# A change to a kernel

A Trainium2 kernel in Tile for eight cores. Each change is traced through the code before it is run; then its result is given, and at the end why.

## The inputs

From the reference program:

~~~python
D_MODEL = 1024
BATCH = 1
SEQ = 128
DEPTH = 2
DEC_BATCH = 1
DEC_SEQ = 1024
PAST_LEN = 128
GRID_W = 64
N_MIXERS = 2
N_FNET = (DEPTH + 1) // 2
N_HGRN = DEPTH // 2
FNET_GROUPS = 4
FNET_GROUP_DIM = D_MODEL // FNET_GROUPS
HGRN_EXPAND = 128
HGRN_HEADS = D_MODEL // HGRN_EXPAND
HGRN_DK = HGRN_EXPAND
HGRN_DV = D_MODEL // HGRN_HEADS
CHUNK = 32
D_FF = 4 * D_MODEL
N_MOD = 6
EPS = 1e-6
POS_BASE = 10000.0
kernel_name = "hybrid_fnet_hgrn2_diffusion_step"
_drawn_inputs = setup_float32
def setup_float32(seed: int = 0) -> dict:
    key = jax.random.key(0)
    ks = jax.random.split(key, 20)
    f32 = jnp.float32
    nrm = lambda k, s, sc: jax.random.normal(k, s, f32) * sc
    return {
        "x_prompt": nrm(ks[0], (BATCH, SEQ, D_MODEL), 1.0),
        "x_sample": nrm(ks[1], (DEC_BATCH, DEC_SEQ, D_MODEL), 1.0),
        "state_hgrn": nrm(ks[2], (DEC_BATCH, N_HGRN, 2, HGRN_HEADS, HGRN_DK, HGRN_DV), 0.5),
        "c": nrm(ks[3], (DEC_BATCH, D_MODEL), 1.0),
        "c_ctx": nrm(ks[4], (D_MODEL,), 1.0),
        "ada_w": nrm(ks[5], (DEPTH, D_MODEL, N_MOD * D_MODEL), 0.5 * D_MODEL ** -0.5),
        "ada_b": nrm(ks[6], (DEPTH, N_MOD * D_MODEL), 0.02),
        "norm_mix": 1.0 + nrm(ks[7], (DEPTH, D_MODEL), 0.05),
        "norm_mlp": 1.0 + nrm(ks[8], (DEPTH, D_MODEL), 0.05),
        "fnet_wo": nrm(ks[9], (N_FNET, D_MODEL, D_MODEL), D_MODEL ** -0.5),
        "hgrn_w_in": nrm(ks[10], (N_HGRN, D_MODEL, 5 * D_MODEL), D_MODEL ** -0.5),
        "hgrn_lb": nrm(ks[11], (2, DEPTH, D_MODEL), 1.0),
        "hgrn_norm": 1.0 + nrm(ks[12], (N_HGRN, HGRN_DV), 0.05),
        "hgrn_wo": nrm(ks[13], (N_HGRN, D_MODEL, D_MODEL), D_MODEL ** -0.5),
        "mlp_w1": nrm(ks[14], (DEPTH, D_MODEL, D_FF), D_MODEL ** -0.5),
        "mlp_w2": nrm(ks[15], (DEPTH, D_FF, D_MODEL), D_FF ** -0.5),
        "norm_final": 1.0 + nrm(ks[16], (D_MODEL,), 0.05),
    }
def setup_float32(seed=0):
    import zlib
    import numpy as np
    out = dict(_drawn_inputs(seed))
    spreads = {}
    factors = {'state_hgrn': 8.0, 'hgrn_norm': 7.179}
    for name, (base, spread) in spreads.items():
        noise = np.random.default_rng([zlib.crc32(name.encode()), seed]).standard_normal(out[name].shape)
        drawn = base * np.exp(spread * noise) if base else spread * noise
        out[name] = __import__('jax').numpy.asarray(drawn.astype(out[name].dtype))
    for name, factor in factors.items():
        out[name] = (out[name] * factor).astype(out[name].dtype)
    return out
def setup_inputs():
    return {k: jnp.asarray(v).astype(jnp.bfloat16) for k, v in setup_float32(0).items()}
~~~

## The kernel

This version passes the check below. Parts that the changes do not touch are left out, as marked.

~~~python
import math
import numpy as np
import ml_dtypes
import concourse.bass as bass
from concourse import mybir
BF = mybir.dt.bfloat16
F32 = mybir.dt.float32
AF = mybir.ActivationFunctionType
OP = mybir.AluOpType
G8 = [list(range(8))]
D = 1024
EPS = 1e-6
NT = 144
# ... lines 14 to 25 left out
def _consts():
    l2 = np.arange(128)[:, None]
    m2 = np.arange(128)[None, :]
    T = np.zeros((128, 8, 3, 128))
# ... lines 30 to 38 left out
    C = np.cos(ang).reshape(2, 128, 256).transpose(1, 0, 2)
    S = -np.sin(ang).reshape(2, 128, 256).transpose(1, 0, 2)
    CD = np.stack([C, S], axis=2)
    n_tok, d, GW = 1024, 1024, 64
    rows = n_tok // GW
# ... lines 44 to 62 left out
    cm = np.concatenate([np.eye(128), np.full((128, 128), 1 / 1024), np.full((128, 128), 1 / 128), mf, mb], 1)
    return dict(T=_bf(T), CD=_bf(CD), posO=_bf(posO), posC=_bf(posC), sel=_bf(sel), flag=flag, cm=_bf(cm))
# ... lines 65 to 68 left out
HALF = {"A": (0, 64, ((0, 64, 0),)), "B": (64, 144, ((64, 128, 0), (128, 144, 1))), "F": (0, 144, ((0, 128, 0), (128, 144, 1)))}
R = 8
N = 1152
FDO = {1: 432, 2: 540, 3: 612}
FXO = {4: 648, 8: 684, 12: 756}
class Kernel:
    def __init__(self, tc, ins, outs):
        self.tc, self.ins, self.outs = tc, ins, outs
        nc = self.nc = tc.nc
        self.I = {k: nc.inline_tensor(v, name="cst_" + k) for k, v in _consts().items()}
        self.pid = nc.sync.partition_id()
        self.sync, self.vec, self.act, self.gp, self.pe = nc.sync, nc.vector, nc.scalar, nc.gpsimd, nc.tensor
        self.uid = 0
    def ps(self, tag, dt=F32):
        self.uid += 1
# ... lines 84 to 94 stand in the diff
            self.dep(ins, self.ld[-2])
        self.ld.append(ins)
        self.chunks[i] = v
    def consumed(self, i):
        if self.hold is not None:
            self.hold.append(i + R)
        else:
            self.load(i + R)
    def bcast(self, pairs, outs_, waits=True):
        tc = self.tc
        with tc.collective(replica_groups=G8, shared_outs=outs_, sems=len(pairs)) as cc:
            incs = []
            for n, grp in enumerate(pairs):
                inc = 0
                for dst, src, kind, pat in grp:
                    inc += cc.remote_dma_broadcast_einops(dst, src, remote_sem=cc.sems[n], **{kind: pat})
                incs.append(inc)
# ... lines 112 to 123 stand in the diff
        pst = self.ps("psn")
        ps = pst[:, 0:32 * n].rearrange("p (t c) -> p t c", c=2)
        for t in range(16 * n):
            i, j, q = t // 16, (t % 16) // 4, t % 4
            self.pe.matmul(ps[:, t, :], lhsT=recv[:, j, i, q * 128:(q + 1) * 128], rhs=self.sel[:], start=True, stop=True)
        modT, vec, gT = self.modT[l], self.vec, self.gT
        vec.tensor_copy(modT[:, 16 * i0:16 * (i0 + n), :], ps)
        if i0 == 0:
            for p in range(2):
                vec.scalar_tensor_tensor(out=self.Am[l][:, :, p], in0=modT[:, 8:16, p], scalar=1.0, in1=gT[:, :, l], op0=OP.add, op1=OP.mult)
        if i0 + n == 3:
            for p in range(2):
                vec.scalar_tensor_tensor(out=self.Af[l][:, :, p], in0=modT[:, 32:40, p], scalar=1.0, in1=gT[:, :, 2 + l], op0=OP.add, op1=OP.mult)
    def stat_mm(self, psn, half, c):
        lo, hi, _ = HALF[half]
        self.pe.matmul(psn[:, 0:hi - lo], lhsT=self.ones1k, rhs=self.sqT[:, c, lo:hi], start=(c == 0), stop=(c == 7), skip_group_check=True)
    def resid_sq(self, acc, half, l, g0, c):
        lo, hi, pieces = HALF[half]
        for a, b, p in pieces:
            self.vec.scalar_tensor_tensor(out=self.xT[:, c, a:b], in0=acc[:, a - lo:b - lo], scalar=self.modT[l][:, g0 + c, p:p + 1], in1=self.xT[:, c, a:b], op0=OP.mult, op1=OP.add)
        self.act.activation(out=self.sqT[:, c, lo:hi], in_=self.xT[:, c, lo:hi], func=AF.Square)
    def rstd(self, psn, half):
        lo, hi, _ = HALF[half]
        self.act.activation(out=self.rr[:, lo:hi], in_=psn[:, 0:hi - lo], func=AF.Ln, bias=self.epst[:])
        self.act.activation(out=self.rr[:, lo:hi], in_=self.rr[:, lo:hi], func=AF.Exp, scale=-0.5)
    def apply_mod(self, half, A, l, sh0, dst):
# ... lines 150 to 163 stand in the diff
            acc = self.ps("acc")
            for k in range(8):
                self.pe.matmul(acc[:, 0:NT], lhsT=self.chunks[w0 + k // 4][:, k % 4, c * 128:(c + 1) * 128], rhs=rhs_of(k), start=(k == 0), stop=(k == 7))
            if c:
                self.stat_mm(psn, "F", c - 1)
            self.resid_sq(acc, "F", l, 16, c)
        self.stat_mm(psn, "F", 7)
# ... lines 171 to 181 stand in the diff
            pst = self.ps("psh")
            ps = pst[:, 0:3 * NT].rearrange("p (a t) -> p a t", a=3)
            for jj in range(n):
                j = j0 + jj
                for k in range(8):
                    pe.matmul(ps[:, jj, :], lhsT=self.chunks[w0 + j // 4][:, k, (j % 4) * 128:(j % 4 + 1) * 128], rhs=hT[:, k, :], start=(k == 0), stop=(k == 7))
                if j % 4 == 3:
                    self.consumed(w0 + j // 4)
            r = self.pp.tile([128, 3, NT], BF, name="relu", tag="relu", bufs=2)
            act.activation(out=r[:, 0:n, :], in_=ps[:, 0:n, :], func=AF.Relu)
            vec.tensor_tensor(out=hid[:, j0:j0 + n, :], in0=r[:, 0:n, :], in1=r[:, 0:n, :], op=OP.mult)
# ... lines 193 to 216 stand in the diff
            with tc.sbuf_pool(name="wpool", bufs=1) as self.wp:
                self.setup()
# ... lines 219 to 225 stand in the diff
        w1src = lambda l, i: (8, ins["mlp_w1"][l, :, i * 512:(i + 1) * 512].rearrange("(k p) c -> p k c", p=128))
        w2src = lambda l, i: (16, ins["mlp_w2"][l, (i % 2) * 2048:(i % 2 + 1) * 2048, (i // 2) * 256:(i // 2 + 1) * 256].rearrange("(k p) c -> p k c", p=128))
        wosrc = lambda a, i: (4, a[0, i * 512:(i + 1) * 512, :].rearrange("(k p) c -> p k c", p=128))
        self.srcs, self.chunks, self.ld, self.hold = [], {}, [], None
        for l, a in ((0, ins["fnet_wo"]), (1, ins["hgrn_wo"])):
            self.srcs += [wosrc(a, i) for i in range(2)] + [w1src(l, i) for i in range(8)] + [w2src(l, i) for i in range(8)]
        T = lambda shape, dt, name: pp.tile(shape, dt, name=name)
        self.cm = cm = T([128, 5, 128], BF, "cm")
# ... lines 234 to 239 left out
        self.ident, self.ones1k, self.ones128, self.mask_f, self.mask_b = (cm[:, i, :] for i in range(5))
        self.epst = T([128, 1], F32, "epst")
# ... lines 242 to 244 left out
        self.xT = T([128, 8, NT], F32, "xT")
        self.modT = [T([128, 48, 2], F32, f"modT{l}") for l in range(2)]
        self.gT = T([128, 8, 5], F32, "gT")
        self.Am = [T([128, 8, 2], F32, f"Am{l}") for l in range(2)]
        self.Af = [T([128, 8, 2], F32, f"Af{l}") for l in range(2)]
        self.hT = T([128, 8 * NT], BF, "hT")
        self.u = T([128, 8 * NT], BF, "u")
        self.rr = T([128, NT], F32, "rr")
        self.sqT = T([128, 8, NT], BF, "sqT")
        self.hid = T([128, 32, NT], BF, "hid")
    def fnet(self):
        tc, nc, ins, I, pid = self.tc, self.nc, self.ins, self.I, self.pid
        sync, act, vec, gp, pe = self.sync, self.act, self.vec, self.gp, self.pe
        ident = self.ident
        with tc.sbuf_pool(name="fnet", bufs=1) as fp:
# ... lines 260 to 264 left out
            Tt = fp.tile([128, 8, 384], BF, name="T")
            CD = fp.tile([128, 2, 2, 256], BF, name="CD")
            adw = [fp.tile([128, 2048], BF, name=f"adw{i}") for i in range(3)]
            recv = fp.tile([17, 4, 3, 512], BF, name="recv")
            rows = fp.tile([128, 3, 512], BF, name="rows")
# ... lines 270 to 277 left out
            sync.dma_start(out=posC[:], in_=I["posC"][bass.ds(pid, 1), :, :, :].rearrange("a p k t -> p (a k) t"))
            gp.dma_start(out=self.rowsg[0:2, :], in_=ins["norm_mix"][:, :])
            gp.dma_start(out=self.rowsg[2:4, :], in_=ins["norm_mlp"][:, :])
            gp.dma_start(out=self.rowsg[4:5, :], in_=ins["norm_final"][:].rearrange("(a f) -> a f", a=1))
            gp.dma_start(out=self.sel[:], in_=I["sel"][:, :])
# ... lines 283 to 299 stand in the diff
            xs = fp.tile([128, D], BF, name="xs")
            vec.tensor_tensor(out=xs[:], in0=xo[:], in1=posO[:], op=OP.add)
            ssq = fp.tile([128, 2], F32, name="ssq")
            vec.memset(ssq[:], 1.0)
            junk = fp.tile([128, D], BF, name="junk")
            act.activation(out=junk[:], in_=xs[:], func=AF.Square, accum_out=ssq[:, 0:1])
# ... lines 306 to 312 stand in the diff
            xcs = fp.tile([128, 8, 128], BF, name="xcs")
            vec.tensor_tensor(out=xcs[:], in0=xc[:, 0:8, :], in1=posC[:], op=OP.add)
            pst = self.ps("psh", BF)
            pst2 = self.ps("psh", BF)
# ... lines 317 to 319 left out
            psg = self.ps("psn")
# ... lines 321 to 329 left out
            tt = lambda o, a, b, op: vec.tensor_tensor(out=o, in0=a, in1=b, op=op)
# ... lines 331 to 347 left out
            Z = fp.tile([128, 8, 2, NT], BF, name="Z")
            Zr = fp.tile([128, 8, 2, NT], BF, name="Zr")
            for n_ev, m1 in enumerate((8, 2, 6, 0, 4, 1, 7, 3, 5)):
                pz = self.ps(("psh", "acc")[n_ev % 2])
                if m1 == 8:
                    pe.matmul(pz[:, 0:256], lhsT=xn[:, 8, :], rhs=Tt[:, 0, 0:256], start=True, stop=True)
                    dst = Z[:, :, :, 128:NT]
                else:
                    conj = m1 in (1, 2, 5)
                    a0, b0 = (128, 0) if conj else (0, 128)
                    two = m1 in im
                    pe.matmul(pz[:, 0:256], lhsT=re[m1], rhs=Tt[:, m1, a0:a0 + 256], start=True, stop=not two)
                    if two:
                        pe.matmul(pz[:, 0:256], lhsT=im[m1], rhs=Tt[:, m1, b0:b0 + 256], start=False, stop=True)
# ... lines 362 to 368 stand in the diff
            AF0 = fp.tile([128, 8, 2], F32, name="AF0")
            dc = fp.tile([128, 8, 2], F32, name="dc")
            for p, (L, nrm) in enumerate(((1024, 1 / 512.0), (128, 1 / math.sqrt(128 * 256.0)))):
                vec.tensor_scalar(out=AF0[:, :, p], in0=self.Am[0][:, :, p], scalar1=nrm, scalar2=None, op0=OP.mult)
# ... lines 373 to 384 stand in the diff
                    i = 0
                    for kb in range(2):
# ... lines 387 to 393 stand in the diff
        sync, act, vec, gp, pe = self.sync, self.act, self.vec, self.gp, self.pe
        hp, ident = self.hp, self.ident
        sig = [hp.tile([128, N], F32, name=f"sig{d}") for d in range(2)]
        kk = [hp.tile([128, N], BF, name=f"kk{d}") for d in range(2)]
        Bc = [hp.tile([128, N + 1], F32, name=f"B{d}") for d in range(2)]
        qs = hp.tile([128, N], BF, name="qs")
        sg = hp.tile([128, N], BF, name="sg")
        v = hp.tile([128, 9, 128], BF, name="v")
        S0 = hp.tile([128, 2, 128], BF, name="S0")
        stf = hp.tile([128, 2, 128], BF, name="stf")
        lbc = hp.tile([128, 5], F32, name="lbc")
# ... lines 405 to 414 stand in the diff
        def scan_set(pool, d):
            t = {n: pool.tile([128, N], BF, name=f"{n}{d}") for n in ("Qb", "Q32", "Q128", "K128")}
            t["K4"] = pool.tile([128, 36, 160], BF, name=f"K4{d}")
            t["KX"] = pool.tile([128, 9, 4, 128], BF, name=f"KX{d}")
            return t
        ss = [scan_set(hp, 0), None]
        gp.memset(ss[0]["K4"][:], 0.0)
        gp.memset(ss[0]["KX"][:], 0.0)
        hpp_ctx = tc.sbuf_pool(name="hgp", bufs=1, reuse_waits="tile")
# ... lines 424 to 431 left out
        def mod1_load(p):
            a = hp.tile([128, 2048], BF, name=f"adw1_{p}", tag="adw1")
            r = hp.tile([17, 4, 1, 512], BF, name=f"recv1_{p}", tag="recv1")
            sync.dma_start(out=a[:], in_=ins["ada_w"][1, :, p * 2048:(p + 1) * 2048])
            sync.dma_start(out=r[16:17, :, :, :], in_=ins["ada_b"][1:2, p * 2048:(p + 1) * 2048].rearrange("a (i j f) -> a j i f", i=1, j=4))
            return a, r
        def mod1_rows(p, ar):
            rows = hp.tile([128, 1, 512], BF, name=f"rows1_{p}", tag="rows1")
            self.mod_rows(1, lambda i, j: ar[0][:, j * 512:(j + 1) * 512], rows)
            self.bcast([self.mod_pairs(ar[1], rows)], [ar[1][:]])
        def after_w1():
            self.mod_rows(1, lambda i, j: adw1[:, j * 512:(j + 1) * 512], rows1)
            self.bcast([self.mod_pairs(recv1, rows1)], [recv1[:]])
            for s in (1, 2, 0, 4, 3):
# ... lines 446 to 464 stand in the diff
        ar1 = mod1_load(1)
        for i in held:
            self.load(i)
        act.preload_act_table_set("silu_and_others")
        th, hb, hbn, bf = (small[:, i, :] for i in range(4))
        lv = lbc[:, 0:4].rearrange("p (d e) -> p d e", e=2)
        vec.tensor_tensor(out=th, in0=lv[:, :, 1], in1=lv[:, :, 0], op=OP.subtract)
        act.activation(out=th, in_=th, func=AF.Tanh, scale=0.5)
        vec.tensor_scalar(out=hb, in0=th, scalar1=-0.25, scalar2=0.25, op0=OP.mult, op1=OP.add)
        vec.tensor_scalar(out=hbn, in0=th, scalar1=0.25, scalar2=-0.25, op0=OP.mult, op1=OP.add)
        vec.tensor_scalar(out=bf, in0=th, scalar1=0.5, scalar2=0.5, op0=OP.mult, op1=OP.add)
        vec.tensor_scalar(out=bf, in0=bf, scalar1=FLOOR, scalar2=None, op0=OP.max)
        vec.tensor_tensor(out=bf, in0=bf, in1=hb, op=OP.add)
        vT = hp.tile([128, 9, 128], BF, name="vT", tag="kT")[:].rearrange("p a b -> p (a b)")
        dsts = {3: (vT, AF.Copy, 1.0), 0: (qs, AF.Silu, 1.0), 4: (sg, AF.Silu, 1.0), 1: (sig[0], AF.Tanh, 0.5), 2: (sig[1], AF.Tanh, 0.5)}
        def proj_mm(s, c):
            ps = self.ps("psh")
# ... lines 482 to 486 left out
        def proj_ev(s, c, ps):
            dst, fn, sc = dsts[s]
# ... lines 489 to 514 left out
        def factors(d):
# ... lines 516 to 545 left out
            else:
                sub(FQ, e32b, midv)
                sub(FS, bc(qb, 9, 16), mid16)
                sub(FK, mid16, bc(kb, 9, 16))
# ... lines 550 to 559 stand in the diff
            fw = d == 0
            t = ss[d]
            K4, KX = t["K4"], t["KX"]
            diag = K4[:].rearrange("p m (j y) -> p m j y", y=40)[:, :, :, 0:8]
            diagn = K4[:].rearrange("p (n m) y -> p n (m y)", n=9).rearrange("p n (j y) -> p n j y", y=40)[:, :, :, 0:8]
# ... lines 565 to 574 stand in the diff
                dst = K4[:, :, o0:o0 + 40 * n].rearrange("p m (j y) -> p m j y", y=40)[:, :, :, 0:8]
                src = diag[:, :, 0:n, :] if fw else diag[:, :, dl:4, :]
                ops.append(lambda dst=dst, src=src, dl=dl, n=n: mul(p42(dst), p42(src), fac(FDO[dl], 36, n)))
            for i in range(3):
                w = 4 * (i + 1)
                if fw:
                    dst, src = KX[:, :, i + 1, 0:8 * w], diagn[:, :, 0:w, :]
                else:
                    dst, src = KX[:, :, 2 - i, 128 - 8 * w:128], diagn[:, :, 16 - w:16, :]
                dst = dst.rearrange("p n (j u) -> p n j u", u=8)
                ops.append(lambda dst=dst, src=src, w=w: mul(p42(dst), p42(src), fac(FXO[w], 9, w)))
# ... lines 586 to 592 stand in the diff
        for d in range(2):
            prep1b(d)
            factors(d)
        for s in (0, 4):
            proj(s, "B")
# ... lines 598 to 602 left out
        for g in range(3):
            pst = self.ps("psh", BF)
# ... lines 605 to 609 left out
        po = [self.ps("acc") for _ in range(3)]
        with tc.sbuf_pool(name="hgs", bufs=1, reuse_waits="tile") as hs:
            ss[1] = scan_set(hs, 1)
            K4, KX = ss[1]["K4"], ss[1]["KX"]
            for j in range(3):
# ... lines 615 to 664 stand in the diff
        pe, act, vec = self.pe, self.act, self.vec
# ... lines 666 to 699 stand in the diff
                pe.matmul(ps[:, o + 32 * i:o + 32 * i + 32], lhsT=t["KX"][:, n, i, :], rhs=t["Q32"][:, n * 128 + 32 * i:n * 128 + 32 * i + 32], start=(n == tiles[0] and i == 0), stop=False, skip_group_check=True)
        for n in tiles:
            o = (n - n0) * 128
            for b in range(4):
# ... lines 704 to 711 stand in the diff
                pe.matmul(po[:, o:o + 128], lhsT=t["Sb"][:, n, :], rhs=t["Q128"][:, n * 128:(n + 1) * 128], start=(d == 0 and n == tiles[0]), stop=False, skip_group_check=True)
# ... lines 713 to 736 stand in the diff
            sync.dma_start(out=o1[0:64], in_=yall[0:64])
# ... lines 738 to 741 stand in the diff
~~~

## The check

Each version is built for the chip and then run in the instruction-level simulator with its race detector on. The run must end, and the outputs must be finite and agree with the reference within bounds. A version can fail by a data race, a semaphore race, a deadlock, NaN or inf, wrong values, a read of memory that it has not written, or a refusal by the build. The simulator fills memory that was never written with NaN and refuses most reads of bytes that still belong to an earlier tile. Tile gives a tile its slot at its first write; tiles of one tag take their slots in the order in which the code first writes them, while other ready work may be reordered; a deadlock over slots is found when the kernel is built. The race detector takes semaphore waits and drains, with what follows from them, as order. Queue order serves between TensorE's matmuls and transposes, except in the row-tile case below; on another engine it does not order a compute instruction's write after an earlier compute instruction's read, whatever the distance. It also counts as data races, when nothing orders them, two engines on one PSUM bank and 32-partition quadrant, reads included; two matmuls from different row tiles of one tiling mode into one bank and quadrant; and two Pool instructions in which different Q7 cores both read or both write the same 16 partitions, the cores being counted from each operand's start partition. A wait on an engine's compute instruction covers its earlier compute instructions. Most reads of SBUF or PSUM bytes last written under another tensor's name are refused, padding included.

## Change 1, to the kernel above

~~~diff
--- before.py
+++ after.py
@@ -84,11 +84,11 @@
         return self.psp.tile([128, 512 if dt == F32 else 1024], dt, name=f"ps{self.uid}", tag=tag, bufs={"acc": 3, "psh": 3, "psn": 2}[tag])
     def dep(self, a, b):
         self.tc.add_manual_dep(a.ins, b.ins.name, mybir.DependencyInfo(mybir.DependencyClass.Sync, mybir.DependencyReason.DATA), reason="order loads")
-    def load(self, i):
-        if i >= len(self.srcs):
+    def load(self, i, pool=None):
+        if i >= len(self.srcs) or (i >= 28 and pool is None):
             return
         kn, src = self.srcs[i]
-        t = self.wp.tile([128, 4096], BF, name=f"wr{i}", tag="wr", bufs=R)
+        t = self.wp.tile([128, 4096], BF, name=f"wr{i}", tag="wr", bufs=R) if pool is None else pool.tile([128, 4096], BF, name=f"wr{i}")
         v = t[:].rearrange("p (k c) -> p k c", k=kn)
         ins = self.sync.dma_start(out=v, in_=src)
         if len(self.ld) >= 2:
@@ -112,12 +112,17 @@
             for n, grp in enumerate(pairs):
                 w = cc.wait_inc(cc.sems[n], incs[n], acquire=[g[0] for g in grp])
         return w
+    def warm(self, n):
+        ps = self.ps("acc")
+        for _ in range(n):
+            self.pe.matmul(ps[:], lhsT=self.ident, rhs=self.cm[:, 1:5, :], start=True, stop=True)
     def mod_rows(self, n, adw, rows):
         for i in range(n):
             ps = self.ps("psn")
             for j in range(4):
                 self.pe.matmul(ps[32 * j:32 * j + 32, :], lhsT=self.scb[:], rhs=adw(i, j), start=True, stop=True, tile_position=(0, 32 * j), skip_group_check=True)
-            (self.vec.tensor_copy if i % 2 == 0 else self.act.copy)(rows[:, i, :], ps[:])
+            ev = (self.vec.tensor_copy if i % 2 == 0 else self.act.copy)(rows[:, i, :], ps[:])
+        return ev
     def mod_pairs(self, recv, rows):
         return [(recv[0:16, j, :, :].rearrange("p i f -> p (i f)"), rows[32 * j:32 * j + 2, :, :].rearrange("p i f -> p (i f)"), "repeat", "R p f -> S (R p) f") for j in range(4)]
     def mod_cols(self, l, i0, n, recv):
@@ -150,14 +155,22 @@
         lo, hi, pieces = HALF[half]
         w = hi - lo
         u = self.u[:, 8 * lo:8 * hi].rearrange("p (k t) -> p k t", k=8)
+        modT = self.modT[l]
+        ka = {64: (3, 5), 80: (1, 3, 5, 7), 144: (1, 3, 5)}[w]
         for k0 in (0, 4):
-            self.vec.tensor_tensor(out=u[:, k0:k0 + 4, :], in0=self.xT[:, k0:k0 + 4, lo:hi], in1=self.rr[:, lo:hi].unsqueeze(1).to_broadcast([128, 4, w]), op=OP.mult)
+            ks = slice(k0, k0 + 4)
+            self.vec.tensor_tensor(out=u[:, ks, :], in0=self.xT[:, ks, lo:hi], in1=self.rr[:, lo:hi].unsqueeze(1).to_broadcast([128, 4, w]), op=OP.mult)
+            if w > 64:
+                up = u[:, ks, w - 16:w]
+                b16 = lambda x: x.unsqueeze(2).to_broadcast([128, 4, 16])
+                self.gp.tensor_tensor(out=up, in0=up, in1=b16(A[:, ks, 1]), op=OP.mult)
+                self.gp.tensor_tensor(out=dst(slice(k0, k0 + 4))[:, :, w - 16:w], in0=up, in1=b16(modT[:, sh0 + k0:sh0 + k0 + 4, 1]), op=OP.add)
+            a, b, p = pieces[0]
             for k in range(k0, k0 + 4):
-                for a, b, p in pieces:
-                    if (k % 2 == 1) if p == 0 else (k % 4 != 0):
-                        self.act.activation(out=dst(k)[:, a - lo:b - lo], in_=u[:, k, a - lo:b - lo], func=AF.Identity, scale=A[:, k, p:p + 1], bias=self.modT[l][:, sh0 + k, p:p + 1])
-                    else:
-                        self.vec.tensor_scalar(out=dst(k)[:, a - lo:b - lo], in0=u[:, k, a - lo:b - lo], scalar1=A[:, k, p:p + 1], scalar2=self.modT[l][:, sh0 + k, p:p + 1], op0=OP.mult, op1=OP.add)
+                if k in ka:
+                    self.act.activation(out=dst(k)[:, 0:b - a], in_=u[:, k, 0:b - a], func=AF.Identity, scale=A[:, k, 0:1], bias=modT[:, sh0 + k, 0:1])
+                else:
+                    self.vec.tensor_scalar(out=dst(k)[:, 0:b - a], in0=u[:, k, 0:b - a], scalar1=A[:, k, 0:1], scalar2=modT[:, sh0 + k, 0:1], op0=OP.mult, op1=OP.add)
     def proj_out(self, w0, rhs_of, l):
         psn = self.ps("psn")
         for c in range(8):
@@ -171,11 +184,11 @@
         self.consumed(w0)
         self.consumed(w0 + 1)
         self.rstd(psn, "F")
-    def mlp(self, l, after_w1, after):
+    def mlp(self, l, after_w1, after, mid=None):
         pe, act, vec = self.pe, self.act, self.vec
         w0 = 18 * l + 2
         hT = self.hT[:].rearrange("p (k t) -> p k t", k=8)
-        self.apply_mod("F", self.Af[l], l, 24, lambda k: hT[:, k, :])
+        self.apply_mod("F", self.Af[l], l, 24, lambda k: hT[:, k])
         hid = self.hid
         for j0 in range(0, 32, 3):
             n = min(3, 32 - j0)
@@ -193,24 +206,40 @@
         after_w1()
         psn = {"A": self.ps("psn"), "B": self.ps("psn")}
         pend = None
-        seq = [("A", 0), ("A", 1), ("B", 0), ("A", 2), ("B", 1), ("A", 3), ("B", 2), ("B", 3)]
-        for half, q in seq:
+        seq = [("A", 0), ("A", 1), ("B", 0), ("A", 2), ("B", 1), ("A", 3), ("B", 2), ("B", 3)] if l == 0 else [(h, q) for h in "AB" for q in range(4)]
+        pT = {}
+        def flush(psn_, half, c):
+            if l == 0:
+                self.stat_mm(psn_, half, c)
+            else:
+                lo, hi, _ = HALF[half]
+                w = hi - lo
+                self.pe.matmul(psn_[0:w, 0:1], lhsT=self.sqT[:, c, lo:hi], rhs=self.ones1k[:, 0:1], start=(c == 0), stop=(c == 7), skip_group_check=True)
+                self.pe.transpose(pT[half][0:w, c * 128:(c + 1) * 128], self.u[:, 8 * lo + c * w:8 * lo + (c + 1) * w], self.ident)
+        for n, (half, q) in enumerate(seq):
             lo, hi, _ = HALF[half]
+            w = hi - lo
+            if l == 1 and half not in pT:
+                pT[half] = self.ps("psh", BF)
             for c in (2 * q, 2 * q + 1):
                 acc = self.ps("acc")
                 for k in range(32):
                     pe.matmul(acc[:, 0:hi - lo], lhsT=self.chunks[w0 + 8 + 2 * q + k // 16][:, k % 16, (c % 2) * 128:(c % 2 + 1) * 128], rhs=hid[:, k, lo:hi], start=(k == 0), stop=(k == 31))
                 if pend:
-                    self.stat_mm(*pend)
+                    flush(*pend)
                 self.resid_sq(acc, half, l, 40, c)
+                if l == 1:
+                    act.activation(out=self.u[:, 8 * lo + c * w:8 * lo + (c + 1) * w], in_=self.xT[:, c, lo:hi], func=AF.Copy, scale=self.gT[:, c, 4:5])
                 if pend and pend[1] == "A" and pend[2] == 7:
-                    after(psn["A"], "A")
+                    after(psn["A"], "A", pT.get("A"))
                 pend = (psn[half], half, c)
             if half == "B":
                 self.consumed(w0 + 8 + 2 * q)
                 self.consumed(w0 + 8 + 2 * q + 1)
-        self.stat_mm(*pend)
-        after(psn["B"], "B")
+            if n == 2 and mid:
+                mid()
+        flush(*pend)
+        after(psn["B"], "B", pT.get("B"))
     def run(self):
         tc = self.tc
         with tc.sbuf_pool(name="pers", bufs=1) as self.pp, tc.psum_pool(name="ps", bufs=1) as self.psp:
@@ -219,7 +248,10 @@
                 self.fnet()
                 with tc.sbuf_pool(name="hg", bufs=1, reuse_waits="tile") as self.hp:
                     self.hgrn()
-                self.mlp(1, lambda: None, self.finish)
+                with tc.sbuf_pool(name="wp2", bufs=1, reuse_waits="tile") as wp2, tc.sbuf_pool(name="fin", bufs=1, reuse_waits="tile") as self.fin:
+                    for i in range(28, 36):
+                        self.load(i, wp2)
+                    self.mlp(1, lambda: None, self.finish)
     def setup(self):
         nc, ins, I, pp = self.nc, self.ins, self.I, self.pp
         sync, act, vec, gp = self.sync, self.act, self.vec, self.gp
@@ -283,17 +315,8 @@
             gp.dma_start(out=recv[16:17, :, :, :], in_=ins["ada_b"][0:1, :].rearrange("a (i j f) -> a j i f", i=3, j=4))
             gp.dma_start(out=self.lbr[:], in_=ins["hgrn_lb"][:, :, :].rearrange("a b f -> (a b) f"))
             gp.dma_start(out=self.gnr[:], in_=ins["hgrn_norm"][:, :])
-            tl = sync.dma_start(out=Tt[:], in_=I["T"][:, :, :, :].rearrange("p a b c -> p a (b c)"))
+            sync.dma_start(out=Tt[:], in_=I["T"][:, :, :, :].rearrange("p a b c -> p a (b c)"))
             sync.dma_start(out=self.flag[:], in_=I["flag"][bass.ds(pid, 1), :, :].rearrange("a p f -> p (a f)"))
-            for i in range(3):
-                al = sync.dma_start(out=adw[i][:], in_=ins["ada_w"][0, :, i * 2048:(i + 1) * 2048])
-                if i == 0:
-                    self.dep(al, tl)
-            sync.dma_start(out=CD[:], in_=I["CD"][:, :, :, :])
-            self.ld.append(tl)
-            self.ld.append(al)
-            for i in range(R):
-                self.load(i)
             act.preload_act_table_set("silu_and_others")
             act.activation(out=self.scb[:, 0:2], in_=self.cc_f[:], func=AF.Silu)
             act.preload_act_table_set("natural_log_exp_and_others")
@@ -306,7 +329,12 @@
             act.activation(out=junk[0:16, :], in_=xp[:], func=AF.Square, accum_out=ssq[0:16, 1:2])
             rst = fp.tile([128, 2], F32, name="rst")
             act.activation(out=rst[:], in_=ssq[:], func=AF.Ln, scale=1 / 1024, bias=self.epst[:])
-            act.activation(out=rst[:], in_=rst[:], func=AF.Exp, scale=-0.5)
+            rexp = act.activation(out=rst[:], in_=rst[:], func=AF.Exp, scale=-0.5)
+            for i in range(3):
+                al = sync.dma_start(out=adw[i][:], in_=ins["ada_w"][0, :, i * 2048:(i + 1) * 2048])
+                if i == 0:
+                    self.dep(al, rexp)
+            sync.dma_start(out=CD[:], in_=I["CD"][:, :, :, :])
             rcol = fp.tile([128, 8, 1], F32, name="rcol")
             rcolp = fp.tile([128, 1], F32, name="rcolp")
             self.bcast([[(rcol[:], rst[:, 0:1], "repeat", "R p f -> S p R f"), (rcolp[:], rst[0:16, 1:2], "repeat", "R p f -> S (R p) f")]], [rcol[:], rcolp[:]])
@@ -362,7 +390,11 @@
                     dst = Z[:, :, :, m1:128:8]
                 src = pz[:, 0:256].rearrange("p (c d u) -> p c d u", c=2, d=8)
                 (vec.tensor_copy if n_ev % 2 else act.copy)(dst.rearrange("p d c u -> p c d u"), src)
-            self.mod_rows(3, lambda i, j: adw[i][:, j * 512:(j + 1) * 512], rows)
+            ev = self.mod_rows(3, lambda i, j: adw[i][:, j * 512:(j + 1) * 512], rows)
+            self.ld += [ev, ev]
+            for i in range(R):
+                self.load(i)
+            self.warm(9)
             fl = lambda x: x[:].rearrange("p r c t -> p r (c t)")
             self.bcast([[(fl(Zr), fl(Z), "rearrange", "R p S f -> S p R f")], self.mod_pairs(recv, rows)], [Zr[:], recv[:]])
             self.mod_cols(0, 0, 3, recv)
@@ -373,12 +405,14 @@
                 vec.tensor_scalar(out=dc[:, :, p], in0=self.modT[0][:, 0:8, p], scalar1=self.flag[:, 0:1], scalar2=L * nrm, op0=OP.mult, op1=OP.mult)
             U = fp.tile([128, 8, 2, NT], BF, name="U")
             mix = fp.tile([128, 8, NT], BF, name="mix")
+            for k in range(8):
+                vec.tensor_scalar(out=U[:, k, :, 0:128], in0=Zr[:, k, :, 0:128], scalar1=AF0[:, k, 0:1], scalar2=None, op0=OP.mult)
+                act.activation(out=U[:, k, :, 128:NT], in_=Zr[:, k, :, 128:NT], func=AF.Identity, scale=AF0[:, k, 1:2])
+                if k % 2:
+                    g2 = slice(k - 1, k + 1)
+                    tt(U[:, g2, 0, 0:129:128], U[:, g2, 0, 0:129:128], dc[:, g2, :], OP.add)
             for g in range(4):
                 g2 = slice(2 * g, 2 * g + 2)
-                for k in (2 * g, 2 * g + 1):
-                    vec.tensor_scalar(out=U[:, k, :, 0:128], in0=Zr[:, k, :, 0:128], scalar1=AF0[:, k, 0:1], scalar2=None, op0=OP.mult)
-                    act.activation(out=U[:, k, :, 128:NT], in_=Zr[:, k, :, 128:NT], func=AF.Identity, scale=AF0[:, k, 1:2])
-                tt(U[:, g2, 0, 0:129:128], U[:, g2, 0, 0:129:128], dc[:, g2, :], OP.add)
                 pst = self.ps("psh")
                 px = pst[:, 0:2 * NT].rearrange("p (o t) -> p o t", o=2)
                 for o in range(2):
@@ -387,7 +421,7 @@
                         for cs in range(2):
                             pe.matmul(px[:, o, :], lhsT=CD[:, kb, cs, o * 128:(o + 1) * 128], rhs=U[:, 2 * g + kb, cs, :], start=(i == 0), stop=(i == 3))
                             i += 1
-                act.copy(mix[:, g2, :], px)
+                (act.copy if g % 2 else vec.tensor_copy)(mix[:, g2, :], px)
             self.proj_out(0, lambda k: mix[:, k, :], 0)
     def hgrn(self):
         tc, nc, ins, outs, pid = self.tc, self.nc, self.ins, self.outs, self.pid
@@ -405,10 +439,10 @@
         small = hp.tile([128, 6, 2], F32, name="small")
         hf = self.hid[:].rearrange("p a b -> p (a b)").bitcast(F32)
         Fd = [hf[:, 0:864], hf[:, 864:1728]]
-        FE = hp.tile([128, 864, 2], BF, name="FE")
+        FEd = [hp.tile([128, 864, 2], BF, name=f"FE{d}") for d in range(2)]
         da = [hp.tile([128, 9], F32, name=f"da{d}") for d in range(2)]
-        E1 = hp.tile([128, N], BF, name="E1")
-        E2 = hp.tile([128, N], BF, name="E2")
+        E1d = [hp.tile([128, N], BF, name="E1"), self.u]
+        E2d = [hp.tile([128, N], BF, name="E2"), self.sqT[:].rearrange("p a b -> p (a b)")]
         adw1 = hp.tile([128, 2048], BF, name="adw1_0", tag="adw1")
         recv1 = hp.tile([17, 4, 1, 512], BF, name="recv1_0", tag="recv1")
         rows1 = hp.tile([128, 1, 512], BF, name="rows1_0", tag="rows1")
@@ -446,19 +480,20 @@
                 sync.dma_start(out=win[:, :, s, :], in_=ins["hgrn_w_in"][0, :, bass.ds(pid * 128 + s * 1024, 128)].rearrange("(k p) c -> p k c", p=128))
             self.hold = []
             sync.dma_start(out=S0[:], in_=ins["state_hgrn"][0, 0, :, 0, :, :].rearrange("d p f -> p d f"))
+        def mid():
             self.mod_cols(1, 0, 1, recv1)
-            pl = self.ps("psn")
+            pl = self.ps("acc")
             pe.matmul(pl[:, 0:4], lhsT=self.lbr[:], rhs=ident[0:4, 0:4], start=True, stop=True)
             pe.matmul(pl[:, 4:5], lhsT=self.gnr[:], rhs=ident[0:1, 0:1], start=True, stop=True)
             vec.tensor_copy(lbc[:], pl[:, 0:5])
-        def after(psn, half):
+        def after(psn, half, _):
             lo, hi, _ = HALF[half]
             self.rstd(psn, half)
             src = self.hT[:, 8 * lo:8 * hi].rearrange("p (k t) -> p k t", k=8)
-            self.apply_mod(half, self.Am[1], 1, 0, lambda k: src[:, k, :])
+            self.apply_mod(half, self.Am[1], 1, 0, lambda k: src[:, k])
             dst = hview[half].rearrange("p r k t -> p r (k t)")
             self.agw = self.bcast([[(dst, self.hT[:, 8 * lo:8 * hi], "repeat", "R p f -> S p R f")]], [dst])
-        self.mlp(0, after_w1, after)
+        self.mlp(0, after_w1, after, mid)
         held, self.hold = self.hold, None
         self.ld.append(self.agw)
         self.ld.append(self.agw)
@@ -550,10 +585,10 @@
             sub(da[d][:], e128e, e128s)
         def prep2_act(d):
             sgn = 1.0 if d == 0 else -1.0
-            act.activation(out=E2[:], in_=sig[d][:], func=AF.Exp, scale=-sgn)
-            act.activation(out=E1[:], in_=sig[d][:], func=AF.Exp, scale=sgn)
-            for a, b in ((432, 864), (0, 432)):
-                act.activation(out=FE[:, a:b, :], in_=Fd[d][:, a:b].unsqueeze(2).to_broadcast([128, b - a, 2]), func=AF.Exp)
+            act.activation(out=E2d[d][:], in_=sig[d][:], func=AF.Exp, scale=-sgn)
+            for a, b in ((0, 432), (432, 864)):
+                act.activation(out=FEd[d][:, a:b, :], in_=Fd[d][:, a:b].unsqueeze(2).to_broadcast([128, b - a, 2]), func=AF.Exp)
+            act.activation(out=E1d[d][:], in_=sig[d][:], func=AF.Exp, scale=sgn)
             act.activation(out=da[d][:], in_=da[d][:], func=AF.Exp)
         mul = lambda o, a, b: vec.tensor_tensor(out=o, in0=a, in1=b, op=OP.mult)
         def prep2_dve(d):
@@ -565,10 +600,10 @@
             p42 = lambda x: x.rearrange("p m j (v w) -> p m j v w", w=2)
             r84 = lambda x: x.rearrange("p (m j u) -> p m j u", j=4, u=8)
             def fac(o, m, n):
-                return FE[:, o:o + m * n, :].rearrange("p (m c) w -> p m c w", c=n).unsqueeze(3).to_broadcast([128, m, n, 4, 2])
+                return FEd[d][:, o:o + m * n, :].rearrange("p (m c) w -> p m c w", c=n).unsqueeze(3).to_broadcast([128, m, n, 4, 2])
             ops = []
-            ops.append(lambda: mul(diag, r84(kk[d][:]), r84(E2[:])))
-            ops.append(lambda: mul(t["Qb"][:], qs[:], E1[:]))
+            ops.append(lambda: mul(diag, r84(kk[d][:]), r84(E2d[d][:])))
+            ops.append(lambda: mul(t["Qb"][:], qs[:], E1d[d][:]))
             for dl in (1, 2, 3):
                 n = 4 - dl
                 o0 = 32 * dl if fw else 8 * dl
@@ -586,7 +621,7 @@
             ops.append(lambda: mul(p42(r84(t["K128"][:])), p42(diag), fac(288, 36, 4)))
             ops.append(lambda: mul(p42(r84(t["Q32"][:])), p42(r84(t["Qb"][:])), fac(0, 36, 4)))
             ops.append(lambda: mul(p42(r84(t["Q128"][:])), p42(r84(t["Qb"][:])), fac(144, 36, 4)))
-            return ops
+            return [ops[i] for i in (0, 8, 2, 3, 4, 5, 6, 7, 1, 9, 10)]
         for d in range(2):
             prep1a(d)
         act.preload_act_table_set("silu_and_others")
@@ -615,50 +650,97 @@
                 gp.memset(K4[:, :, 32 * (j + 1):32 * (j + 1) + 8 * (j + 1)], 0.0)
             for i in range(4):
                 gp.memset(KX[:, :, i, 0:32 * (i + 1)], 0.0)
-            for op in prep2_dve(0):
+            prep2_act(1)
+            o0, o1 = prep2_dve(0), prep2_dve(1)
+            GF = ((0, 1, 2), (3, 4, 5), (6, 7, 8))
+            GB = ((8, 7, 6), (5, 4, 3), (2, 1, 0))
+            sc = lambda d, g: self.sc_mm(ss[d], g)
+            mk = lambda d, g, p: self.sc_mask(hp, p, self.mask_f if d == 0 else self.mask_b)
+            pom = lambda d, g, sm: self.po_mm(d, ss[d], g, po[min(g) // 3], v, sm)
+            for op in o0[0:2]:
                 op()
-            prep2_act(1)
-            st = [self.states(hp, d, ss[d], v, S0, da[d], stf) for d in range(2)]
-            st[0]()
+            for op in o0[2:]:
+                op()
+            ch0 = self.states(hp, 0, ss[0], v, S0, da[0], stf)
+            p0 = sc(0, GF[0])
+            ch0.pop(0)()
+            ch0.pop(0)()
+            o1.pop(0)()
+            p1 = sc(0, GF[1])
+            ch0.pop(0)()
+            ch0.pop(0)()
+            s0 = mk(0, GF[0], p0)
+            o1.pop(0)()
+            ch0.pop(0)()
+            ch0.pop(0)()
+            s1 = mk(0, GF[1], p1)
+            p2 = sc(0, GF[2])
+            o1.pop(0)()
+            ch0.pop(0)()
+            ch0.pop(0)()
+            pom(0, GF[0], s0)
+            pom(0, GF[1], s1)
+            s2 = mk(0, GF[2], p2)
+            ch1 = self.states(hp, 1, ss[1], v, S0, da[1], stf)
+            pom(0, GF[2], s2)
+            for i in range(4):
+                o1.pop(0)()
+                ch1.pop(0)()
             mod1_rows(1, ar1)
-            rest = prep2_dve(1)
-            for i, g in enumerate(((0, 1, 2), (3, 4, 5), (6, 7, 8))):
-                self.scores(hp, 0, ss[0], g, po[i], v, self.mask_f, lambda: [rest.pop(0)() for _ in range(3) if rest])
-            while rest:
-                rest.pop(0)()
-            self.mod_cols(1, 1, 1, ar1[1])
-            ar2 = mod1_load(2)
-            st[1]()
-            mod1_rows(2, ar2)
-            for g in ((8, 7, 6), (5, 4, 3), (2, 1, 0)):
-                self.scores(hp, 1, ss[1], g, po[g[0] // 3], v, self.mask_b, lambda: None)
-        with tc.sbuf_pool(name="hge", bufs=1, reuse_waits="tile") as he:
-            o2 = he.tile([128, 9, 128], BF, name="o2")
-            og = he.tile([128, 9, 128], BF, name="og")
-            rh = he.tile([128, 9, 128], BF, name="rh")
-            lnr = he.tile([128, 9, 128], F32, name="lnr")
-            ov = he.tile([128, 8, NT], BF, name="ov")
-            ovr = he.tile([128, 8, NT], BF, name="ovr")
-            stall = he.tile([128, 8, 2, 128], BF, name="stall")
+            while o1:
+                o1.pop(0)()
+                if ch1:
+                    ch1.pop(0)()
+            while ch1:
+                ch1.pop(0)()
             sgv = sg[:].rearrange("p (n t) -> p n t", n=9)
-            for i in (2, 1, 0):
+            flat9 = lambda x: x.rearrange("p (a b) -> p a b", a=9)
+            o2, og, rh = flat9(self.hT[:]), flat9(self.u[:]), self.sqT[:].rearrange("p a b -> p (a b)").rearrange("p (a b) -> p a b", a=9)
+            ovb = sig[0][:].bitcast(BF)
+            ov = ovb[:, 0:N].rearrange("p (r t) -> p r t", r=8)
+            ovr = ovb[:, N:2 * N].rearrange("p (r t) -> p r t", r=8)
+            stall = sig[1][:].bitcast(BF)[:, 0:2048].rearrange("p (r d f) -> p r d f", r=8, d=2)
+            def epi_a(g):
+                i = min(g) // 3
                 sl = slice(3 * i, 3 * i + 3)
                 pv = po[i][:, 0:384].rearrange("p (a b) -> p a b", a=3)
                 act.activation(out=o2[:, sl, :], in_=pv, func=AF.Square)
+                vec.scalar_tensor_tensor(out=og[:, sl, :], in0=pv, scalar=lbc[:, 4:5], in1=sgv[:, sl, :], op0=OP.mult, op1=OP.mult)
+            def epi_b(g):
+                i = min(g) // 3
+                sl = slice(3 * i, 3 * i + 3)
                 pm = self.ps("psn")
                 pe.matmul(pm[:, 0:384], lhsT=self.ones128, rhs=o2[:, sl, :], start=True, stop=True)
-                act.activation(out=lnr[:, sl, :], in_=pm[:, 0:384].rearrange("p (a b) -> p a b", a=3), func=AF.Ln, bias=self.epst[:])
-                act.activation(out=rh[:, sl, :], in_=lnr[:, sl, :], func=AF.Exp, scale=-0.5)
-                vec.scalar_tensor_tensor(out=og[:, sl, :], in0=pv, scalar=lbc[:, 4:5], in1=sgv[:, sl, :], op0=OP.mult, op1=OP.mult)
+                act.activation(out=pm[:, 0:384], in_=pm[:, 0:384], func=AF.Ln, bias=self.epst[:])
+                act.activation(out=rh[:, sl, :], in_=pm[:, 0:384].rearrange("p (a b) -> p a b", a=3), func=AF.Exp, scale=-0.5)
                 if i == 2:
                     mul(ov[:, 6:8, 0:128], og[:, 6:8, :], rh[:, 6:8, :])
                     mul(ov[:, :, 128:NT], og[:, 8, :].rearrange("p (r u) -> p r u", r=8), rh[:, 8, :].rearrange("p (r u) -> p r u", r=8))
                 else:
                     mul(ov[:, sl, 0:128], og[:, sl, :], rh[:, sl, :])
-            self.bcast([[(ovr[:], ov[:], "rearrange", "R p S f -> S p R f")]], [ovr[:]])
-            self.bcast([[(stall[:].rearrange("p r d f -> p r (d f)"), stf[:].rearrange("p d f -> p (d f)"), "repeat", "R p f -> S p R f")]], [stall[:]])
+            p0 = sc(1, GB[0])
+            s0 = mk(1, GB[0], p0)
+            p1 = sc(1, GB[1])
+            pom(1, GB[0], s0)
+            s1 = mk(1, GB[1], p1)
+            epi_a(GB[0])
+            p2 = sc(1, GB[2])
+            pom(1, GB[1], s1)
+            s2 = mk(1, GB[2], p2)
+            epi_b(GB[0])
+            epi_a(GB[1])
+            pom(1, GB[2], s2)
+            epi_a(GB[2])
+            epi_b(GB[1])
+            epi_b(GB[2])
+            self.bcast([[(ovr, ov, "rearrange", "R p S f -> S p R f")]], [ovr])
+            self.mod_cols(1, 1, 1, ar1[1])
+            ar2 = mod1_load(2)
+            self.warm(10)
+            self.bcast([[(stall.rearrange("p r d f -> p r (d f)"), stf[:].rearrange("p d f -> p (d f)"), "repeat", "R p f -> S p R f")]], [stall])
+            self.proj_out(18, lambda k: ovr[:, k, :], 1)
+            mod1_rows(2, ar2)
             self.mod_cols(1, 2, 1, ar2[1])
-            self.proj_out(18, lambda k: ovr[:, k, :], 1)
             for d in range(2):
                 act.dma_start(out=outs[2][0, 0, d, :, :, :].rearrange("r p f -> p r f"), in_=stall[:, :, d, :])
     def states(self, hp, d, t, v, S0, da, stf):
@@ -666,34 +748,32 @@
         kT = hp.tile([128, 9, 128], BF, name=f"kT{d}", tag="kT")
         Sb = t["Sb"] = hp.tile([128, 8, 128], BF, name=f"Sb{d}", tag="Sb")
         order = list(range(8)) if d == 0 else list(range(7, -1, -1))
-        def run():
-            for g in range(3):
-                pk = self.ps("psn", BF)
-                for i in range(3):
-                    n = 3 * g + i
-                    pe.transpose(pk[:, i * 128:(i + 1) * 128], t["K128"][:, n * 128:(n + 1) * 128], self.ident)
-                act.copy(kT[:, 3 * g:3 * g + 3, :], pk[:, 0:384].rearrange("p (a b) -> p a b", a=3))
+        for g in range(3):
+            pk = self.ps("psn", BF)
+            for i in range(3):
+                n = 3 * g + i
+                pe.transpose(pk[:, i * 128:(i + 1) * 128], t["K128"][:, n * 128:(n + 1) * 128], self.ident)
+            act.copy(kT[:, 3 * g:3 * g + 3, :], pk[:, 0:384].rearrange("p (a b) -> p a b", a=3))
+        pS = [self.ps("psn") for _ in range(2)]
+        sl = lambda i: pS[i // 4][:, (i % 4) * 128:(i % 4 + 1) * 128]
+        for i, n in enumerate([8] + order[:-1]):
+            pe.matmul(sl(i), lhsT=kT[:, n, :], rhs=v[:, n, :], start=(i % 4 == 0), stop=True, skip_group_check=True)
+        steps = []
+        def first():
             act.copy(Sb[:, order[0], :], S0[:, d, :])
-            Sf = S0[:, d, :]
-            pS = None
-            for i, n in enumerate([8] + order[:-1]):
-                if i % 4 == 0:
-                    pS = self.ps("psn")
-                p = pS[:, (i % 4) * 128:(i % 4 + 1) * 128]
-                pe.matmul(p, lhsT=kT[:, n, :], rhs=v[:, n, :], start=True, stop=True)
-                if n == 8:
-                    vec.tensor_copy(stf[:, d, :], p)
-                else:
-                    Sn = hp.tile([128, 128], F32, name="Sn", tag="Sn", bufs=2)
-                    vec.scalar_tensor_tensor(out=Sn[:], in0=Sf, scalar=da[:, n:n + 1], in1=p, op0=OP.mult, op1=OP.add)
-                    Sf = Sn[:]
-                    act.copy(Sb[:, order[i], :], Sn[:])
-        return run
-    def scores(self, hp, d, t, tiles, po, v, mask, fill):
-        pe, vec = self.pe, self.vec
+            act.copy(stf[:, d, :], sl(0))
+        steps.append(first)
+        for i in range(1, 8):
+            def step(i=i, n=order[i - 1]):
+                prev = S0[:, d, :] if i == 1 else sl(i - 1)
+                vec.scalar_tensor_tensor(out=sl(i), in0=prev, scalar=da[:, n:n + 1], in1=sl(i), op0=OP.mult, op1=OP.add)
+                act.copy(Sb[:, order[i], :], sl(i))
+            steps.append(step)
+        return steps
+    def sc_mm(self, t, tiles):
+        pe = self.pe
         ps = self.ps("psh")
         n0 = min(tiles)
-        fill()
         for n in tiles:
             o = (n - n0) * 128
             for i in range(4):
@@ -704,8 +784,14 @@
                 for i in range(4):
                     cl = 32 * b + 8 * i
                     pe.matmul(ps[32 * b:32 * b + 32, o + cl:o + cl + 8], lhsT=t["K4"][:, 4 * n + b, 32 * i:32 * i + 32], rhs=t["Qb"][:, n * 128 + cl:n * 128 + cl + 8], start=False, stop=True, skip_group_check=True, tile_position=(0, 32 * b))
+        return ps
+    def sc_mask(self, hp, ps, mask):
         sm = hp.tile([128, 3, 128], BF, name="sm", tag="sm", bufs=2)
-        vec.tensor_tensor(out=sm[:], in0=ps[:, 0:384].rearrange("p (a b) -> p a b", a=3), in1=mask.unsqueeze(1).to_broadcast([128, 3, 128]), op=OP.mult)
+        self.vec.tensor_tensor(out=sm[:], in0=ps[:, 0:384].rearrange("p (a b) -> p a b", a=3), in1=mask.unsqueeze(1).to_broadcast([128, 3, 128]), op=OP.mult)
+        return sm
+    def po_mm(self, d, t, tiles, po, v, sm):
+        pe = self.pe
+        n0 = min(tiles)
         for n in tiles:
             o = (n - n0) * 128
             if n < 8:
@@ -713,24 +799,18 @@
         for n in tiles:
             o = (n - n0) * 128
             pe.matmul(po[:, o:o + 128], lhsT=v[:, n, :], rhs=sm[:, n - n0, :], start=False, stop=(d == 1), skip_group_check=True)
-    def finish(self, psn, half):
+    def finish(self, psn, half, pt):
         tc, pe, act, vec, sync = self.tc, self.pe, self.act, self.vec, self.sync
         lo, hi, pieces = HALF[half]
         w = hi - lo
-        if half == "A":
-            self.fin_ctx = tc.sbuf_pool(name="fin", bufs=1, reuse_waits="tile")
-            self.fin = self.fin_ctx.__enter__()
         fp = self.fin
-        self.rstd(psn, half)
-        u = self.u[:, 8 * lo:8 * hi].rearrange("p (k t) -> p k t", k=8)
-        pt = self.ps("psh", BF)
+        rs = fp.tile([128, 1], F32, name=f"rs{half}")
+        act.activation(out=rs[0:w], in_=psn[0:w, 0:1], func=AF.Ln, bias=self.epst[0:w])
+        act.activation(out=rs[0:w], in_=rs[0:w], func=AF.Exp, scale=-0.5)
         ys = fp.tile([80, D], BF, name=f"ys{half}")
         yall = fp.tile([80, 8, D], BF, name=f"yall{half}")
-        for k in range(8):
-            vec.scalar_tensor_tensor(out=u[:, k, :], in0=self.xT[:, k, lo:hi], scalar=self.gT[:, k, 4:5], in1=self.rr[:, lo:hi], op0=OP.mult, op1=OP.mult)
-            pe.transpose(pt[0:w, k * 128:(k + 1) * 128], u[:, k, :], self.ident)
-        vec.tensor_copy(ys[0:w, 0:512], pt[0:w, 0:512])
-        act.copy(ys[0:w, 512:1024], pt[0:w, 512:1024])
+        vec.tensor_scalar(out=ys[0:w, 0:512], in0=pt[0:w, 0:512], scalar1=rs[0:w], scalar2=None, op0=OP.mult)
+        act.activation(out=ys[0:w, 512:1024], in_=pt[0:w, 512:1024], func=AF.Copy, scale=rs[0:w])
         self.bcast([[(yall[0:w], ys[0:w], "repeat", "R p f -> S p R f")]], [yall[0:w]])
         o1 = self.outs[1][0, :, :].rearrange("(r p) f -> p r f", p=128)
         if half == "A":
@@ -738,4 +818,3 @@
         else:
             sync.dma_start(out=o1[64:128], in_=yall[0:64])
             sync.dma_start(out=self.outs[0][0, :, :].rearrange("(r p) f -> p r f", p=16), in_=yall[64:80])
-            self.fin_ctx.__exit__(None, None, None)
~~~

### Trace

1. The diff, hunk by hunk.
 - `load` gains `pool`; indices 28 and up load only with a pool.
 - `warm` adds matmuls into an "acc" bank; `mod_rows` returns its last evacuation.
 - `apply_mod` moves the 16-column tail to Pool.
 - `mlp` gains `mid`, `flush`, `pT` (psh) and a half-by-half order for l=1.
 - `run` opens wp2 and fin.
 - fnet reorders its loads and the U loop.
 - hgrn: `FEd`, `E1d`, `E2d` per direction, the last two on `u` and `sqT` for direction 1; `mid` takes mod_cols(1,0) and lbc; prep ops are permuted.
 - The scan is interleaved; the epilogue views hT, u, sqT and sig.
 - `states` returns steps that keep the running state in PSUM; `scores` is split in three.
 - `finish` normalises after the transposes.

2. Load indices. Layer 1 has w0=20: wo is 18 and 19, w1 is 20..27, w2 is 28..35. `consumed(19)` would load 27, the last through wp. `for i in range(28, 36)` fills wp2 with eight distinct names, 8 KiB each. The w2 reads are `w0 + 8 + 2 * q + k // 16`, which is 28..35. All have a writer.

3. `warm`: `rhs=self.cm[:, 1:5, :]` is 4×128=512 columns, one bank. In hgrn, po holds all three acc slots. The call stands after `epi_a(GB[2])`, the last reader of po, so slots come free. Nothing reads the warm result.

4. `apply_mod` for "B": lo=64, w=80. Pool rewrites u columns 64..79, then writes dst 64..79; Act and Vector write 0..63. For "F" the split is 128/16, and for "A" no tail exists. Does the second Pool instruction read another core's partitions? Both operands start at partition 0, so each core reads its own 16, and Tile adds the semaphore. `hT[:, k]` accepts the slice. All Pool operands are SBUF.

5. `mid` and psn, which has two slots. In mlp(0), flush(A0) writes psn A during n=0; flush(B0) writes psn B at n=2. Then `mod_cols(1, 0, 1, recv1)` needs a third tile. Is that a cycle? It gets a slot when `rstd(psn, "A")` has read psn A, which needs only the A matmuls, and these do not need Am[1]. Only the later `apply_mod` does. The waiting matmuls are not ready, and other ready work goes ahead, so the order A, B, mid is satisfiable. `pl` uses acc and reads lbr, gnr and ident only.

6. Scan order. Ops return as 0,8,2,3,4,5,6,7,1,9,10. Three `o1.pop(0)` precede `ch1 = self.states(...)`: diag, K128, the first FDO. The transposes read K128, so it is written. All of o0 runs before ch0. ch0 has 8 steps and is popped 2+2+2+2. `pom(0, GF[0], s0)` needs Sb 0..2, and all 8 are issued. Sb1 takes its slot in ch1's first step, after `pom(0, GF[2], s2)`, the last Sb0 reader.

7. `mod1_rows(1, ar1)` comes after four ch1 steps (first, 1, 2, 3). Its psn tile waits for pS[0], which step 4 still reads as sl(3). Step 4 does not depend on that row work, so it can be scheduled first.

8. pS accumulation: `start=(i % 4 == 0)` clears the bank's bits once, and i=1..3 go to disjoint columns with clear bits and overwrite. By the Trainium skill's PSUM page that idiom is sound.

9. The steps themselves: `prev = S0[:, d, :] if i == 1 else sl(i - 1)` and `vec.scalar_tensor_tensor(out=sl(i), in0=prev, scalar=da[:, n:n + 1], in1=sl(i), ...)`. For i=1, in0 is SBUF and in1 PSUM. For i=2, in0 is sl(1) in pS[0] columns 128..255 and in1 is sl(2), columns 256..383: two PSUM tensor inputs. i=4 has sl(3) in pS[0] and sl(4) in pS[1]; i=7 has sl(6) and sl(7) in pS[1]. So six of seven steps per direction break the rule on the Trainium skill's PSUM page: VectorE takes at most one tensor input from PSUM, and a second is read as zeros with no error. The removed code used `Sn` in F32 SBUF for in0, with only `in1=p` in PSUM.

10. What follows from it? From i=2, sl(i) becomes da·sl(i-1), without the chunk's kᵀv. Sb for six chunks per direction loses its increments. `pom` multiplies Sb with Q128 into po for n<8, so outs[1] changes. stf comes from sl(0) and stays right. The values stay finite. Nothing later restores the sums.

11. Epilogue aliases. `ovr` and `stall` lie in sig, `og` in u, `rh` in sqT. E1d[1] (u) is last read by Qb's mul, E2d[1] (sqT) by diag's; both precede epi_a in program order and in Tile's record. stall takes 2048 of sig[1]'s 2304 bf16, ov and ovr 1152 each of sig[0]'s. The peer writes name `[ovr]` and `[stall]` as shared outs.

12. `finish`: pT has 8×128 bf16, one 2 KiB bank; the u columns are written by Act before `pe.transpose`. rs[0:w] is written by Ln from `psn[0:w, 0:1]`, filled by c=0..7. The first "A" call follows flush of A7.

13. Space while hgs is open: wp 65536; visible hg tiles about 87.8 KB, now with 3456 more for FE and 1024 fewer for Sn; hgs 29952; persistent about 28 KB. That is roughly 211.4 KB of about 212,800 B. Lines 234-239 and 242-244 are left out, so the total cannot be formed exactly; no refusal is claimed.

14. Weighing. The slot waits and aliases close. The one fault on every schedule is step 9's pair of PSUM inputs, met in ch0's third step. A refusal of the operand pair at the build is possible, but the skill states that no error is reported and zeros are read. The forecast is finite, wrong values in the sample output.

Verdict before the run: it gives wrong values (chance of passing: 37 in 100).

### Result

The version was refused by the build.

~~~text
AssertionError: scalar_tensor_tensor: in0 and in1 cannot both be in PSUM; an instruction reads at most one non-scalar input from PSUM (copy one to SBUF first)
~~~

## Trying a fix

Step 9 found it: from i=2, `prev` is `sl(i - 1)` and `in1` is `sl(i)`, the message's in0 and in1, both slices of the pS banks. A repair can give the running state an SBUF home; columns of `hid` that held the factors Fd serve and need no further space.

~~~diff
--- before.py
+++ after.py
@@ -757,4 +757,6 @@
         pS = [self.ps("psn") for _ in range(2)]
         sl = lambda i: pS[i // 4][:, (i % 4) * 128:(i % 4 + 1) * 128]
+        hf = self.hid[:].rearrange("p a b -> p (a b)").bitcast(F32)
+        sf = lambda i: hf[:, 864 * d + 128 * (i % 6):864 * d + 128 * (i % 6) + 128]
         for i, n in enumerate([8] + order[:-1]):
             pe.matmul(sl(i), lhsT=kT[:, n, :], rhs=v[:, n, :], start=(i % 4 == 0), stop=True, skip_group_check=True)
@@ -766,7 +768,7 @@
         for i in range(1, 8):
             def step(i=i, n=order[i - 1]):
-                prev = S0[:, d, :] if i == 1 else sl(i - 1)
-                vec.scalar_tensor_tensor(out=sl(i), in0=prev, scalar=da[:, n:n + 1], in1=sl(i), op0=OP.mult, op1=OP.add)
-                act.copy(Sb[:, order[i], :], sl(i))
+                prev = S0[:, d, :] if i == 1 else sf(i - 1)
+                vec.scalar_tensor_tensor(out=sf(i), in0=prev, scalar=da[:, n:n + 1], in1=sl(i), op0=OP.mult, op1=OP.add)
+                act.copy(Sb[:, order[i], :], sf(i))
             steps.append(step)
         return steps
~~~

Each step now reads only `sl(i)` from PSUM, and the state stays fp32. Six slots of 128 columns fit in the 864 of each direction, whose factors both `prep2_act` calls have read by then; Tile orders the overwrite. pS[0] is also free before `mod1_rows(1, ar1)`. No space is added, but the total near 212992 bytes was never checked, and the third psn tile in `mid` or a left-out use of `hid` could still fail. Chance of passing: 62 in 100.

The patched version deadlocked.

~~~text
concourse.bass_interp.DeadlockException: Deadlock detected!
Tile ps51_1177 (needed by I-1178, InstMatmult from kernel.py::133) is waiting for a slot of tag 'psn' of pool 'ps' (bufs=2); all of that tag's slots are held by ps43_958, ps44_959.
Tile recv1_1_1605 (needed by I-1607, InstDMACopy from kernel.py::470) is waiting for a slot of tag 'recv1' of pool 'hg' (bufs=1); all of that tag's slots are held by recv1_0_592.
If the tiles on a line above must be live at the same time, raise bufs= for their tag or give some of them another tag.
Core 0, ins I-1179, InstMatmult from kernel.py::133 deadlocked waiting for instruction I-1178, InstMatmult from kernel.py::133 to start in instruction I-1179
Core 0, ins I-1180, InstMatmult from kernel.py::133 deadlocked waiting for instruction I-1179, InstMatmult from kernel.py::133 to start in instruction I-1180
[cut]
~~~

### A second try, on top of the first

The refusal of two PSUM inputs is gone; a second fault that it hid now shows, as the first forecast feared. `mlp(0)` opens the "psn" tiles A and B (ps43, ps44), and both sums are started when `mid()` runs at n == 2. Its `mod_cols` asks for a third, ps51, of two slots. A is released only by `rstd` after `flush` of A7, whose matmuls stand later in the code, and the message shows matmuls queued behind I-1178. The change moved `mod_cols` from `after_w1` into `mid` and so set this off. The recv1_1 line follows: recv1_0 is held until these matmuls read it. The repair needs a slot whose release precedes the call. All "psh" readers in this mlp, the Relu activations, precede `mid`, so that tag serves; psn cannot grow, since 3+3+2 fill the eight banks.

~~~diff
--- before.py
+++ after.py
@@ -126,6 +126,6 @@
     def mod_pairs(self, recv, rows):
         return [(recv[0:16, j, :, :].rearrange("p i f -> p (i f)"), rows[32 * j:32 * j + 2, :, :].rearrange("p i f -> p (i f)"), "repeat", "R p f -> S (R p) f") for j in range(4)]
-    def mod_cols(self, l, i0, n, recv):
-        pst = self.ps("psn")
+    def mod_cols(self, l, i0, n, recv, tag="psn"):
+        pst = self.ps(tag)
         ps = pst[:, 0:32 * n].rearrange("p (t c) -> p t c", c=2)
         for t in range(16 * n):
@@ -482,5 +482,5 @@
             sync.dma_start(out=S0[:], in_=ins["state_hgrn"][0, 0, :, 0, :, :].rearrange("d p f -> p d f"))
         def mid():
-            self.mod_cols(1, 0, 1, recv1)
+            self.mod_cols(1, 0, 1, recv1, "psh")
             pl = self.ps("acc")
             pe.matmul(pl[:, 0:4], lhsT=self.lbr[:], rhs=ident[0:4, 0:4], start=True, stop=True)
~~~

In `mlp(0)` no `pT` exists, so three psh slots clear after the Relu activations and psn keeps only A and B. Later, pS[0] is last read by step 3, before `mod1_rows(1, ar1)` wants its slot; po is read by all `epi_a` calls before `warm(10)`. No slot cycle remains in the printed lines. Race reports on the reused `hid`, `u`, `sqT` and `sig`, or value errors in code not yet simulated, stay possible. Chance of passing: 73 in 100.

The patched version passed the check.

The run confirms that the operand pair and the "psn" deadlock are both cured in the check; the patched version was not run on a chip. The running state no longer stays in PSUM, which gives up that part of the change; the stepwise interleaving, and `mod_cols` inside `mid`, remain. The first forecast's "have read by then" rests for direction 0 on a `prep2_act` call in left-out lines; the printed reads of `FEd[0]` before `ch0` make it likely.

## Why change 1 failed

Two rules decide. An instruction may read at most one non-scalar input from PSUM: the build's message says so, and the Trainium skill's PSUM page gives VectorE the same limit. Before the change `Sf` was `S0` or the F32 `Sn` tile, both in SBUF. The second rule is that a further tile of a full tag can be written only after the last use of a tile that holds one of the slots. Before the change `mod_cols` stood in `after_w1`, ahead of the first writes of psn A and B.

The trace in hindsight. Step 9 found the first fault, and its count, six of seven steps per direction, is right. Step 14 then gave "the skill states that no error is reported and zeros are read" more weight than the refusal at the build, which it had itself called possible. That sentence concerns execution. Both operands come from `self.ps("psn")`, so the builder can see the pair, and a refusal should have been ranked ahead of wrong values. Step 10's wrong sums never arise, since no program was built.

Step 5 asked the right question about the third "psn" tile and answered it wrongly. "The waiting matmuls are not ready, and other ready work goes ahead" needs later TensorE work, up to the flush of A7, to overtake the matmuls of `mod_cols`. The first try's run deadlocked there. Where an engine keeps its written order, a slot whose release lies behind the waiting instructions on the same engine should have been counted as a cycle. Step 14's "The slot waits and aliases close" and its count of one fault are false for the same reason.

Step 7 leaned on the same overtaking. The patched version does not need it: `pS[0]` has its last reader in step 3, issued before `mod1_rows(1, ar1)`. That version passed with the scan order of step 6 and the pools of step 13; it adds no tile, and the running state takes columns of `hid`.

To carry over. When a change keeps a running value in PSUM instead of an SBUF tile, check for each loop index that no VectorE instruction then takes two tensor inputs from PSUM. If such a pair is visible in the code, forecast a refusal by the build, not wrong values. When a call moves into a loop, count the tiles of its tag that are open there. If all slots are held, the release needs later work of the same engine, and that engine's order is fixed, as by `tc.manual_schedule`, do not count on reordering to break the wait; forecast a deadlock.
